# A change to a kernel

A Trainium2 kernel in Tile for eight cores. Each change is traced through the code before it is run; then its result is given, and at the end why.

## The inputs

From the reference program:

~~~python
D_MODEL = 1024
BATCH = 1
SEQ = 1024
DEPTH = 1
SB_HEADS = 8
SB_HEAD_DIM = 128
SB_WIDTH = SB_HEADS * SB_HEAD_DIM
SB_BLOCK = 128
GDN_HEADS = 8
GDN_HEAD_DIM = 128
GDN_WIDTH = GDN_HEADS * GDN_HEAD_DIM
GDN_CONV = 4
GDN_CHUNK = 64
PEER_HEADS = 8
PEER_N_KEYS = 128
PEER_N_EXPERTS = PEER_N_KEYS * PEER_N_KEYS
PEER_D_KEY = 256
PEER_HALF = PEER_D_KEY // 2
PEER_TOPK = 16
PEER_TOKEN_BLOCK = 128
IN_WIDTH = 3 * SB_WIDTH + 3 * GDN_WIDTH + GDN_WIDTH + 2 * GDN_HEADS + 2 * D_MODEL
EPS = 1e-6
kernel_name = "hybrid_stickbreak_gdn_peer_block"
_drawn_inputs = setup_float32
def setup_float32(seed: int = 0) -> dict:
    key = jax.random.key(0)
    ks = jax.random.split(key, 20)
    f32 = jnp.float32
    nrm = lambda k, shape, scale: jax.random.normal(k, shape, f32) * scale
    gain = lambda k, shape: 1.0 + 0.02 * jax.random.normal(k, shape, f32)
    dt = jnp.exp(jax.random.uniform(ks[7], (DEPTH, GDN_HEADS), f32, np.log(1e-3), np.log(1e-1)))
    return {
        "x": jax.random.normal(ks[0], (BATCH, SEQ, D_MODEL), f32),
        "mix_norm_w": gain(ks[1], (DEPTH, D_MODEL)),
        "w_in": nrm(ks[2], (DEPTH, D_MODEL, IN_WIDTH), D_MODEL ** -0.5),
        "sb_q_norm_w": gain(ks[3], (DEPTH, SB_HEAD_DIM)),
        "sb_k_norm_w": gain(ks[4], (DEPTH, SB_HEAD_DIM)),
        "gdn_conv_w": nrm(ks[5], (DEPTH, GDN_CONV, 3 * GDN_WIDTH), GDN_CONV ** -0.5),
        "gdn_a_log": jnp.log(jax.random.uniform(ks[6], (DEPTH, GDN_HEADS), f32, 1.0, 16.0)),
        "gdn_dt_bias": dt + jnp.log(-jnp.expm1(-dt)),
        "gdn_out_norm_w": gain(ks[8], (DEPTH, GDN_HEAD_DIM)),
        "w_branch_sb": nrm(ks[9], (DEPTH, SB_WIDTH, D_MODEL), SB_WIDTH ** -0.5),
        "w_branch_gdn": nrm(ks[10], (DEPTH, GDN_WIDTH, D_MODEL), GDN_WIDTH ** -0.5),
        "w_out": nrm(ks[11], (DEPTH, D_MODEL, D_MODEL), D_MODEL ** -0.5),
        "ffn_norm_w": gain(ks[12], (DEPTH, D_MODEL)),
        "peer_w_q": nrm(ks[13], (DEPTH, D_MODEL, PEER_HEADS * PEER_D_KEY), D_MODEL ** -0.5),
        "peer_keys1": nrm(ks[14], (DEPTH, PEER_HEADS, PEER_N_KEYS, PEER_HALF), PEER_HALF ** -0.5),
        "peer_keys2": nrm(ks[15], (DEPTH, PEER_HEADS, PEER_N_KEYS, PEER_HALF), PEER_HALF ** -0.5),
        "peer_u": nrm(ks[16], (DEPTH, PEER_N_EXPERTS, D_MODEL), D_MODEL ** -0.5),
        "peer_v": nrm(ks[17], (DEPTH, PEER_N_EXPERTS, D_MODEL), PEER_TOPK ** -0.5),
    }
def setup_float32(seed=0):
    import zlib
    import numpy as np
    out = dict(_drawn_inputs(seed))
    spreads = {}
    factors = {'mix_norm_w': 2.896,
     'sb_q_norm_w': 7.777,
     'sb_k_norm_w': 7.49,
     'gdn_out_norm_w': 4.96,
     'ffn_norm_w': 24.874}
    for name, (base, spread) in spreads.items():
        noise = np.random.default_rng([zlib.crc32(name.encode()), seed]).standard_normal(out[name].shape)
        drawn = base * np.exp(spread * noise) if base else spread * noise
        out[name] = __import__('jax').numpy.asarray(drawn.astype(out[name].dtype))
    for name, factor in factors.items():
        out[name] = (out[name] * factor).astype(out[name].dtype)
    return out
def setup_inputs():
    return {k: jnp.asarray(v).astype(jnp.bfloat16) for k, v in setup_float32(0).items()}
~~~

## The kernel

This version passes the check below. Parts that the changes do not touch are left out, as marked.

~~~python
import numpy as np
import ml_dtypes
import concourse.bass as bass
import concourse.tile as tile
from concourse import mybir
from contextlib import ExitStack
F32 = mybir.dt.float32
F32R = mybir.dt.float32r
BF = mybir.dt.bfloat16
I32 = mybir.dt.int32
U32 = mybir.dt.uint32
A = mybir.ActivationFunctionType
ALU = mybir.AluOpType
AX = mybir.AxisListType
ET = mybir.EngineType
S = 1024
D = 1024
P = 128
C = 128
NCH = 8
EPS = 1e-6
GROUPS = [list(range(8))]
HYPER = [(0, 1, 16), (1, 1, 8), (2, 1, 5), (3, 1, 4), (4, 1, 3), (5, 3, 2), (8, 8, 1)]
NCAND = 50
LNEXP = "natural_log_exp_and_others"
def input_shard_spec():
    ax = ("core_a", "core_b", "hbm")
    return {
        "gdn_a_log": (None, ax),
        "gdn_dt_bias": (None, ax),
        "peer_u": (None, ax, None),
        "peer_v": (None, ax, None),
    }
def _consts():
    j = np.arange(P)[:, None]
    i = np.arange(P)[None, :]
    out = [np.eye(P), (j == 0) * np.ones((P, P)), (j == 64) * np.ones((P, P)), (i >= j) * 1.0,
           np.where(j > i, -1.0, 0.0), -np.ones((P, P)), (i > j) * 1.0, np.ones((P, P))]
    for lev in range(7):
        s = 1 << lev
        out.append(((i // (2 * s) == j // (2 * s)) & ((i // s) % 2 == 1) & ((j // s) % 2 == 0)) * 1.0)
    return np.stack(out, 1).astype(ml_dtypes.bfloat16)
class Region:
    def __init__(self, mem, lo, hi):
        self.mem, self.at, self.hi, self.rings = mem, lo * 1024, hi * 1024, {}
    def take(self, shape, dt):
        n = int(np.prod(shape[1:])) * (2 if dt == BF else 4)
        o = self.at
        self.at = (o + n + 31) // 32 * 32
        assert self.at <= self.hi, (self.at, self.hi)
        return o
    def tile(self, shape, dt, name, tag=None, ring=1):
        key = tag or name
        if key not in self.rings:
            self.rings[key] = [[self.take(shape, dt) for _ in range(ring)], 0]
        r = self.rings[key]
        o = r[0][r[1] % len(r[0])]
        r[1] += 1
        return self.mem.tile(shape, dt, name=name, tag=f"{name}_{o}", offset=o)
def kernel(tc, ins, outs, dbg=None):
# ... lines 61 to 63 left out
    def dump(name, ap):
        if dbg is not None and name in dbg:
            nc.gpsimd.dma_start(out=dbg[name][tuple(slice(None) for _ in ap.shape)], in_=ap)
    with ExitStack() as top:
        mem = top.enter_context(tc.sbuf_pool(name="mem", bufs=1))
        ps = top.enter_context(tc.psum_pool(name="ps", bufs=8))
        R = lambda lo, hi: Region(mem, lo, hi)
        def bank(dt=F32, n=512):
            return ps.tile([P, n], dt, name="bk", tag="bk")
        def exchange(dst, src, **kw):
            with tc.collective(replica_groups=GROUPS, shared_outs=[dst], sems=1) as cc:
                (sem,) = cc.sems
                inc = cc.remote_dma_broadcast_einops(dst, src, remote_sem=sem, **kw)
                cc.wait_inc(sem, 16, acquire=[dst])
        H = lambda hf: slice(hf * 512, hf * 512 + 512)
# ... lines 79 to 83 left out
        XR = R(152, 198)
        WSC = R(126, 152)
        cst = nc.inline_tensor(_consts())
        cb = P0.tile([P, 15, P], BF, "cb")
        nc.sync.dma_start(out=cb[:, 0:1, :], in_=cst[:, 0:1, :])
        smr, smr2 = P0.tile([32, P], BF, "smr"), P0.tile([32, P], BF, "smr2")
        rows = lambda name: ins[name][0, :].rearrange("(k p) -> k p", p=P)
        ab16 = P0.tile([P, 8, 16], BF, "ab16")
        ad_r = P0.tile([P, 2], BF, "ad_r")
        xr = [XR.tile([P, D], BF, f"xr{t}") for t in range(8)]
        raws = {}
        order = [4096, 3072, 5120, 0, 1024, 2048, 6144]
        def load_w(off):
            raw = WSC.tile([P, 8, P], BF, "wraw", ring=3)
            nc.sync.dma_start(out=raw[:], in_=ins["w_in"][0, :, bass.ds(pid * P + off, P)].rearrange("(k p) c -> p k c", p=P))
            return raw
# ... lines 100 to 120 left out
        cf = P0.tile([P, 4, P], F32, "cf")
        selr = P0.tile([P, 2, P], F32R, "selr")
        onesr = P0.tile([P, P], F32R, "onesr")
        nonesr = P0.tile([P, P], F32R, "nonesr")
# ... lines 125 to 127 left out
        eps = P0.tile([P, 1], F32, "eps")
        one = P0.tile([P, 1], F32, "one")
        nc.vector.memset(eps[:], EPS)
        nc.vector.memset(one[:], 1.0)
        nega = P0.tile([P, 1], F32, "nega")
        xoT = P0.tile([P, 8, P], BF, "xoT")
        sgT = WD.tile([P, 16, P], F32, "sgT")
        recvo = WD.tile([P, 8, P], BF, "recvo")
        recvg = WD.tile([P, 8, 2, P], BF, "recvg")
        qn = PR.tile([P, S], F32R, "qn")
        kn = PR.tile([P, S], F32R, "kn")
        vn = PR.tile([P, 8, P], BF, "vn")
        gqk = PR.tile([P, NCH, 2, C], F32R, "gqk")
        gv = PR.tile([P, S], F32, "gv")
        zr = PR.tile([P, S], F32, "zr")
        gc = PR.tile([P, S], F32, "gc")
        beta = PR.tile([P, S], F32, "beta")
        nc.scalar.preload_act_table_set(LNEXP)
        XT = R(94, 126)
        xT = XT.tile([P, 8, S], F32R, "xT")
        LG = R(62, 94)
        MS = R(198, 206)
        ssq = P0.tile([P, 8], F32, "ssq")
        rs = P0.tile([P, 8], F32, "rs")
        rsb = MS.tile([P, S], F32, "rsb")
        nc.gpsimd.tensor_copy(cf[:, 0, :], idb)
        sm, sm2 = P0.tile([P, 8], F32, "sm"), P0.tile([P, 24], F32, "sm2")
        mw, cw = sm[:], sm2[:, 0:12].rearrange("p (j i) -> p j i", j=3)
        fw, qw, kw_, gow = sm2[:, 12:20], sm2[:, 20:21], sm2[:, 21:22], sm2[:, 22:23]
        ad = P0.tile([P, 2], F32, "ad")
        ab = P0.tile([P, 8, 2], BF, "ab")
        def load_x(t, on_act):
            b = bank(BF, 1024)
            for k in range(8):
                nc.tensor.transpose(b[:, k * P:(k + 1) * P], xr[t][:, k * P:(k + 1) * P], idb)
            (nc.scalar.copy if on_act else nc.vector.tensor_copy)(xT[:, :, t * P:(t + 1) * P], b[:].rearrange("p (k c) -> p k c", k=8))
        def sq_x(t):
            jk = WSC.tile([P, D], BF, "jk")
            nc.scalar.activation(out=jk[:], in_=xr[t][:], func=A.Square, accum_out=ssq[:, t:t + 1])
        def rs_of(hf):
            s4 = slice(hf * 4, hf * 4 + 4)
            nc.scalar.activation(out=rs[:, s4], in_=ssq[:, s4], func=A.Ln, scale=1.0 / D, bias=eps[:])
            nc.scalar.activation(out=rs[:, s4], in_=rs[:, s4], func=A.Exp, scale=-0.5)
        def rsb_of(hf):
            b = bank()
            for i in range(4):
                nc.tensor.matmul(b[:, i * P:(i + 1) * P], lhsT=rs[:, hf * 4 + i:hf * 4 + i + 1].to_broadcast([P, P]), rhs=idf, start=True, stop=True)
            nc.scalar.copy(rsb[:, H(hf)], b[:])
        def project(w, hf):
            b = bank()
            for k in range(8):
                nc.tensor.matmul(b[:], lhsT=w[:, k, :], rhs=xT[:, k, H(hf)], start=(k == 0), stop=(k == 7))
            return b
        def conv_diag(j):
            dg = GP.tile([P, 4, P], F32R, "dg", ring=2)
            nc.gpsimd.tensor_tensor(out=dg[:], in0=idf.unsqueeze(1).to_broadcast([P, 4, P]), in1=cw[:, j, :].unsqueeze(2).to_broadcast([P, 4, P]), op=ALU.mult)
            return dg
        def scaled_w(off, pieces=1):
            raw = raws.pop(off)
            w = WSC.tile([P, 8, P], F32R, "wsc", ring=3)
            n = 8 // pieces
            for i in range(pieces):
                kk = slice(i * n, i * n + n)
                nc.gpsimd.tensor_tensor(out=w[:, kk], in0=raw[:, kk], in1=mw[:, kk].unsqueeze(2).to_broadcast([P, n, P]), op=ALU.mult)
            i = order.index(off) + 3
            if i < len(order):
                raws[order[i]] = load_w(order[i])
            return w
        GP = R(184, 198)
        HT = R(24, 28)
        ga = XR.tile([P, S], F32, "ga")
        ge = XR.tile([P, S], F32, "ge")
        G = XR.tile([P, S], F32R, "G")
        hTf = WSC.tile([P, 8, P], F32, "hTf")
        hTh = HT.tile([P, 8, P], BF, "hTh")
        ev = lambda dst, hf, b: nc.vector.tensor_tensor(out=dst, in0=b[:], in1=rsb[:, H(hf)], op=ALU.mult)
        def padded():
            gp = GP.tile([P, S + 4], F32R, "gp", ring=2)
            nc.gpsimd.memset(gp[:, 0:4].bitcast(F32), 0.0)
            return gp
        def ev_pad(gp, hf, b):
            ev(gp[:, 4 + hf * 512:4 + hf * 512 + 512], hf, b)
# ... lines 210 to 224 left out
        wab = WSC.tile([P, 8, P], F32R, "wsc", ring=3)
# ... lines 226 to 258 left out
        def conv(j, gp, dg, sl):
            for hf in range(2):
                b = bank()
                for i in range(4):
                    nc.tensor.matmul(b[:], lhsT=dg[:, i, :], rhs=gp[:, 1 + i + hf * 512:1 + i + hf * 512 + 512], start=(i == 0), stop=(i == 3))
                nc.scalar.activation(out=sl[:, H(hf)], in_=b[:], func=A.Silu)
        sl1, sl0 = LG.tile([P, S], F32, "sl1"), LG.tile([P, S], F32, "sl0")
# ... lines 266 to 278 left out
        rst = MS.tile([P, S], BF, "rst")
# ... lines 280 to 291 left out
        qraw, kraw = [LG.tile([P, S], F32, "qraw", ring=2) for _ in range(2)]
        vT = MS.tile([P, S], BF, "vT")
        def sb_ev(raw, w):
            for hf in range(2):
                ev(raw[:, H(hf)], hf, project(w, hf))
# ... lines 297 to 303 left out
        PB = R(152, 198)
        cols = PB.tile([P, 4, 8], F32, "cols")
        gb = PB.tile([16, C], F32, "gb")
# ... lines 307 to 311 left out
        def norm_sq(src, on_pool=False):
            sq = LG.tile([P, S], F32R, "sq", ring=2)
            if on_pool:
                nc.gpsimd.tensor_tensor(out=sq[:], in0=src, in1=src, op=ALU.mult)
            else:
                nc.scalar.activation(out=sq[:], in_=src, func=A.Square)
            return sq
        def norm(sq, src, dst, wcol, scale_in, view=lambda a: a):
            bs = [bank(), bank()]
            for hf in range(2):
                nc.tensor.matmul(bs[hf][:], lhsT=onesr[:], rhs=sq[:, H(hf)], start=True, stop=True)
            norm_tail(bs, src, dst, wcol, scale_in, view)
        def norm_r(bs, scale_in):
            r = LG.tile([P, S], F32, "rr", ring=2)
            for hf in range(2):
                nc.scalar.activation(out=r[:, H(hf)], in_=bs[hf][:], func=A.Ln, scale=scale_in, bias=eps[:])
            nc.scalar.activation(out=r[:], in_=r[:], func=A.Exp, scale=-0.5)
            return r
        def norm_tail(bs, src, dst, wcol, scale_in, view=lambda a: a):
            r = norm_r(bs, scale_in)
            nc.vector.scalar_tensor_tensor(out=dst, in0=view(src), scalar=wcol, in1=view(r[:]), op0=ALU.mult, op1=ALU.mult)
        DT = PB.tile([P, 8, C], F32, "DT")
        egr = PB.tile([P, 8, C], F32, "egr")
        qe = PB.tile([P, 8, C], F32, "qe")
# ... lines 336 to 349 left out
        DTb = PB.tile([P, 8, C], F32, "DTb")
# ... lines 351 to 369 left out
        qws = P0.tile([P, 1], F32, "qws")
        nc.vector.tensor_scalar(out=qws[:], in0=qw, scalar1=P ** -0.5, scalar2=kw_, op0=ALU.mult, op1=ALU.mult)
        att = PB.tile([P, 8, C], F32, "att")
        nlt = PB.tile([P, 8, C], BF, "nlt")
        kbe = PB.tile([P, 8, P], F32, "kbe")
        kwt = PB.tile([P, 8, P], F32, "kwt")
        vb = PB.tile([P, 8, P], F32, "vb")
        pair = {}
        def gdn_pair(c2):
            b = pair[c2] = bank()
            for i in range(2):
                c = c2 * 2 + i
                nc.tensor.matmul(b[:, i * 256:(i + 1) * 256], lhsT=gqk[:, c, 0, :], rhs=gqk[:, c, :, :], start=True, stop=True)
        def gdn_nlt(c2):
            cs = slice(c2 * 2, c2 * 2 + 2)
            bv = pair[c2][:].rearrange("p (c q t) -> p c q t", c=2, q=2)
            nc.vector.scalar_tensor_tensor(out=nlt[:, cs, :], in0=bv[:, :, 0, :], scalar=-1.0, in1=DTb[:, cs, :], op0=ALU.mult, op1=ALU.mult)
        def gdn_att(c2):
            cs = slice(c2 * 2, c2 * 2 + 2)
            bv = pair[c2][:].rearrange("p (c q t) -> p c q t", c=2, q=2)
            nc.vector.tensor_tensor(out=att[:, cs, :], in0=bv[:, :, 1, :], in1=DT[:, cs, :], op=ALU.mult)
        def gdn_nat(c2):
            b = bank()
            for i in range(2):
                c = c2 * 2 + i
                nc.tensor.transpose(b[:, i * 256:i * 256 + P], gqk[:, c, 0, :].bitcast(F32), idf)
                nc.tensor.transpose(b[:, i * 256 + P:(i + 1) * 256], gv[:, c * C:(c + 1) * C], idf)
            for i in range(2):
                c = c2 * 2 + i
                kk, vv = b[:, i * 256:i * 256 + P], b[:, i * 256 + P:(i + 1) * 256]
                nc.vector.tensor_scalar(out=kbe[:, c, :], in0=kk, scalar1=cols[:, 2, c:c + 1], scalar2=None, op0=ALU.mult)
                nc.scalar.mul(out=kwt[:, c, :], in_=kk, mul=DT[:, c, C - 1:C])
                nc.scalar.mul(out=vb[:, c, :], in_=vv, mul=cols[:, 1, c:c + 1])
        PBS, MS2 = R(126, 152), R(198, 206)
        osb = PBS.tile([P, S], BF, "osb")
        geo = lambda c, j: (max(512 * c, P * j), 512 * (c + 1) - max(512 * c, P * j))
        sbs, zs_, obs, as_ = {}, {}, {}, {}
        def z_mm(c, j):
            t0, n = geo(c, j)
            z = zs_[c, j] = bank()
            nc.tensor.matmul(z[:, :n], lhsT=kn[:, j * P:(j + 1) * P], rhs=qn[:, t0:t0 + n], start=True, stop=True)
        def z_clip(c, j):
            t0, n = geo(c, j)
            zc = MS2.tile([P, 512], F32, "zc", ring=2)
            nc.vector.tensor_scalar(out=zc[:, :n], in0=zs_[c, j][:, :n], scalar1=40.0, scalar2=None, op0=ALU.min)
            zs_[c, j] = zc
        def z_logs(c, j):
            t0, n = geo(c, j)
            zc = zs_[c, j]
            e = PBS.tile([P, 512], F32, "sbe", ring=2)
            o = P if t0 == P * j else 0
            sp = PBS.tile([P, 512], BF, "sp1", ring=3) if c else PBS.tile([P, n], BF, f"sp0{j}")
            m = PBS.tile([P, 512], BF, "ms1", ring=3) if c else PBS.tile([P, n], BF, f"ms0{j}")
            nc.scalar.activation(out=e[:, :n], in_=zc[:, :n], func=A.Exp)
            if n > o:
                nc.scalar.activation(out=sp[:, o:n], in_=e[:, o:n], func=A.Ln, bias=one[:])
            nc.scalar.activation(out=e[:, :n], in_=e[:, :n], func=A.Ln, bias=one[:])
            sp, m = sp[:, :n], m[:, :n]
            nc.gpsimd.tensor_tensor(out=m, in0=zc[:, :n], in1=e[:, :n], op=ALU.subtract)
            if o:
                nc.gpsimd.tensor_tensor(out=sp[:, :P], in0=e[:, :P], in1=m_strict, op=ALU.mult)
            sbs[c, j] = (sp, m)
            if j:
                tl = tails[c, j - 1] = PBS.tile([P, 512], F32R, "tl", ring=4)
                if j == 4 * c + 3:
                    nc.gpsimd.tensor_copy(tl[:, :n], sp)
                else:
                    nn = geo(c, j + 1)[1]
                    nc.gpsimd.tensor_tensor(out=tl[:, n - nn:n], in0=sp[:, n - nn:n], in1=tails[c, j][:, :nn], op=ALU.add)
                    if nn < n:
                        nc.gpsimd.tensor_copy(tl[:, :n - nn], sp[:, :n - nn])
        tails = {}
        def p_sum(c, j):
# ... lines 443 to 448 left out
            if j < nj - 1:
                tt, nn = geo(c, j + 1)
                nc.tensor.matmul(pb[:, tt - t0:n], lhsT=nonesr[:], rhs=tails[c, j][:, :nn], start=False, stop=True)
            a = as_[c, j] = MS2.tile([P, 512], BF, "sba", ring=3)
            nc.scalar.activation(out=a[:, :n], in_=pb[:, :n], func=A.Exp)
            if t0 == P * j:
                nc.gpsimd.tensor_tensor(out=a[:, :P], in0=a[:, :P], in1=m_strict, op=ALU.mult)
        def p_out(c, j):
            nj = 4 * c + 4
            if j == nj - 1:
                obs[c] = bank()
            t0, n = geo(c, j)
            nc.tensor.matmul(obs[c][:, t0 - 512 * c:], lhsT=vn[:, j, :], rhs=as_[c, j][:, :n], start=(j == nj - 1), stop=(j == 0), skip_group_check=True)
            if j == 0:
                nc.vector.tensor_copy(osb[:, H(c)], obs[c][:])
        elast = PB.tile([P, 8, 1], F32, "elast")
        tps, ttps, Ts, TTs, nls = {}, {}, {}, {}, {}
        flat = lambda t: t[:].rearrange("p c t -> p (c t)")
        def masked(g, l, eng):
            nls[g, l] = nl = PB.tile([P, 4, C], BF, f"nl{g}", ring=2)
            eng.tensor_tensor(out=nl[:], in0=nlt[:, g * 4:g * 4 + 4, :], in1=lmask(l).unsqueeze(1).to_broadcast([P, 4, C]), op=ALU.mult)
        def solve_init(g):
            masked(g, 0, nc.vector)
            TTs[g] = PB.tile([P, 4, C], BF, f"TT{g}")
            nc.vector.tensor_tensor(out=TTs[g][:], in0=nls[g, 0][:], in1=idb.unsqueeze(1).to_broadcast([P, 4, C]), op=ALU.add)
            tps[g], ttps[g] = bank(), bank()
            for i in range(4):
                nc.tensor.matmul(tps[g][:, i * C:(i + 1) * C], lhsT=TTs[g][:, i, :], rhs=idb, start=(i == 0), stop=True, skip_group_check=True)
            nc.tensor.matmul(ttps[g][:], lhsT=idb, rhs=flat(TTs[g]), start=True, stop=True, skip_group_check=True)
            Ts[g] = PB.tile([P, 4, C], BF, f"T{g}")
            nc.scalar.copy(flat(Ts[g]), tps[g][:])
        WG = R(62, 86)
        wgs = []
        def load_gates():
            n = len(wgs)
            if n < 4:
                wg = WG.tile([P, 8, 512], BF, "wg", ring=3)
                nc.sync.dma_start(out=wg[:], in_=ins["w_in"][0, :, 7184 + n * 512:7184 + (n + 1) * 512].rearrange("(k p) c -> p k c", p=P))
                wgs.append(wg)
        for n in range(3):
            load_gates()
        U = R(94, 126)
        uTs = [U.tile([P, 8, 1024], BF, "uT0")]
        UR, UR2, UR3 = R(110, 126), R(38, 46), R(198, 206)
        urs = []
        def u_load(ring):
            j = len(urs)
            if j < 16:
                ur = (UR if j < 8 else UR2 if j < 12 else UR3).tile([P, D], BF, "ur", ring=ring)
                nc.sync.dma_start(out=ur[:], in_=ins["peer_u"][0, j * P:(j + 1) * P, :])
                urs.append(ur)
        for _ in range(8):
            u_load(8)
        u_done = [0]
        def u_steps(m, eng=None):
            for j in range(u_done[0], u_done[0] + m):
                b = bank(BF, 1024)
                for k in range(8):
                    nc.tensor.transpose(b[:, k * P:(k + 1) * P], urs[j][:, k * P:(k + 1) * P], idb)
                dst, src = uTs[j // 8][:, :, (j % 8) * P:(j % 8 + 1) * P], b[:].rearrange("p (k e) -> p k e", k=8)
                if eng == "both":
                    nc.scalar.copy(dst[:, 0:4], src[:, 0:4])
                    nc.vector.tensor_copy(dst[:, 4:8], src[:, 4:8])
                elif eng == "act" or (eng is None and j % 2):
                    nc.scalar.copy(dst, src)
                else:
                    nc.vector.tensor_copy(dst, src)
            u_done[0] += m
        gate_mm = [(n, i, k) for n in range(4) for i in range(4) for k in range(8)]
        gbk = {}
        def gates(m):
            for _ in range(min(m, len(gate_mm))):
                n, i, k = gate_mm.pop(0)
                if (i, k) == (0, 0):
                    gbk[n] = bank()
                nc.tensor.matmul(gbk[n][:, i * P:(i + 1) * P], lhsT=wgs[n][:, k, i * P:(i + 1) * P], rhs=hTh[:, k, :], start=(k == 0), stop=(k == 7))
                if (i, k) == (3, 7):
                    load_gates()
                    nc.scalar.copy(sgT[:, n * 4:n * 4 + 4, :].rearrange("p a t -> p (a t)"), gbk[n][:])
        bz = project(wz, 0)
        r_q = norm_r(bq, 1.0 / P)
        for c2 in range(4):
# ... lines 531 to 547 left out
        ev(zr[:, H(1)], 1, bz)
        nc.scalar.activation(out=egr[:], in_=ck(gc[:]), func=A.Exp)
        nc.gpsimd.tensor_tensor(out=kn[:], in0=kraw[:], in1=r_k[:], op=ALU.mult)
        nc.gpsimd.tensor_tensor(out=qe[:], in0=gqk[:, :, 1, :].bitcast(F32), in1=egr[:], op=ALU.mult)
        zl = [(c, j) for c in range(2) for j in reversed(range(4 * c + 4))]
        sums, outs_ = list(zl), list(zl)
        def do_sum():
            if sums:
                p_sum(*sums.pop(0))
        def do_out():
            if len(outs_) > len(sums) + (1 if sums else 0):
                p_out(*outs_.pop(0))
        for l in range(1, 7):
            Aa = {}
            for g in range(2):
# ... lines 563 to 565 left out
                Aa[g] = PB.tile([P, 4, C], BF, f"Aa{g}")
                nc.vector.tensor_copy(flat(Aa[g]), ap_[:])
            if l < 6:
                for g in range(2):
                    masked(g, l + 1, nc.vector)
            gates(8 if l > 1 else 0)
            for g in range(2):
                for i in range(4):
                    nc.tensor.matmul(ttps[g][:, i * C:(i + 1) * C], lhsT=Aa[g][:, i, :], rhs=TTs[g][:, i, :], start=False, stop=True, skip_group_check=True)
                if l < 6:
                    for i in range(4):
                        nc.tensor.matmul(tps[g][:, i * C:(i + 1) * C], lhsT=TTs[g][:, i, :], rhs=Aa[g][:, i, :], start=False, stop=True, skip_group_check=True)
                    Ts[g] = PB.tile([P, 4, C], BF, f"T{g}")
                    nc.scalar.copy(flat(Ts[g]), tps[g][:])
                    TTs[g] = PB.tile([P, 4, C], BF, f"TT{g}")
                    (nc.scalar.copy if g else nc.vector.tensor_copy)(flat(TTs[g]), ttps[g][:])
            if l < 5:
                gdn_nat(l - 1)
            else:
                for k in zl[2 * l - 10:2 * l - 8]:
                    z_mm(*k)
                    z_clip(*k)
                    z_logs(*k)
            gates(8 if l > 1 else 0)
            if l == 1:
                nc.vector.tensor_copy(elast[:], egr[:, :, C - 1:C])
# ... lines 592 to 598 left out
        WBR = R(62, 94)
        wb = []
        def load_branches():
            for nm in ("w_branch_sb", "w_branch_gdn"):
                wb.append(WBR.tile([P, 8, D], BF, nm))
                wload(nc.sync, wb[-1][:], nm)
        wload = lambda eng, dst, name: eng.dma_start(out=dst, in_=ins[name][0].rearrange("(k p) c -> p k c", p=P))
        zs1 = [k for k in zl if k[0]]
        def do_z():
            if zs1:
                k = zs1.pop(0)
                z_mm(*k)
                z_clip(*k)
                z_logs(*k)
        for _ in range(4):
            u_load(4)
        TTf = PB.tile([P, 8, C], F32, "TTf", tag="DTb")
        nkc = PB.tile([P, 8, C], F32, "nkc", tag="egr")
        for g in range(2):
            cs = slice(g * 4, g * 4 + 4)
            nc.vector.tensor_copy(TTf[:, cs, :].rearrange("p c t -> p (c t)"), ttps[g][:])
        do_z()
        do_sum()
        for g in range(2):
            cs = slice(g * 4, g * 4 + 4)
            b = bank()
            for i in range(4):
# ... lines 626 to 628 left out
        oT = PB.tile([P, S], F32, "oT", tag="DT")
        sq = PR.tile([P, S], F32R, "sqo", tag="gc")
        r = PR.tile([P, S], F32, "ro", tag="beta")
        og = PB.tile([P, 2, S], BF, "og", tag="kbe")
        su = PR.tile([P, S], F32, "su", tag="gv")
        def z_silu(hf):
            nc.vector.tensor_scalar(out=su[:, H(hf)], in0=zr[:, H(hf)], scalar1=-1.0, scalar2=40.0, op0=ALU.mult, op1=ALU.min)
            nc.scalar.activation(out=su[:, H(hf)], in_=su[:, H(hf)], func=A.Exp)
            nc.scalar.activation(out=su[:, H(hf)], in_=su[:, H(hf)], func=A.Ln, bias=one[:])
        def gdn_sq(h):
            nc.scalar.activation(out=sq[:, h], in_=oT[:, h], func=A.Square)
        def gdn_var(h):
            n = h.stop - h.start
            b = bank()
            nc.tensor.matmul(b[:, :n], lhsT=onesr[:], rhs=sq[:, h], start=True, stop=True)
            nc.scalar.activation(out=r[:, h], in_=b[:, :n], func=A.Ln, scale=1.0 / P, bias=eps[:])
        def gdn_scale(h):
            nc.vector.scalar_tensor_tensor(out=r[:, h], in0=r[:, h], scalar=-0.5, in1=su[:, h], op0=ALU.mult, op1=ALU.subtract)
            nc.scalar.activation(out=r[:, h], in_=r[:, h], func=A.Exp)
        def gdn_out2(h):
            nc.vector.tensor_tensor(out=r[:, h], in0=r[:, h], in1=zr[:, h], op=ALU.mult)
            nc.vector.scalar_tensor_tensor(out=oT[:, h], in0=oT[:, h], scalar=gow, in1=r[:, h], op0=ALU.mult, op1=ALU.mult)
            nc.scalar.copy(og[:, 0, h], oT[:, h])
            nc.vector.tensor_tensor(out=og[:, 1, h], in0=oT[:, h], in1=og[:, 0, h], op=ALU.subtract)
        st = None
        s1, s2, s3 = slice(0, 512), slice(512, 896), slice(896, 1024)
        for c in range(8):
            vbk = bank()
            nc.tensor.matmul(vbk[:, :P], lhsT=TTf[:, c, :], rhs=vb[:, c, :], start=True, stop=(c == 0))
            do_out()
            if c:
                nc.tensor.matmul(vbk[:, :P], lhsT=nkc[:, c, :], rhs=st[:], start=False, stop=True)
            gates(6)
            vnew = PB.tile([P, P], F32, "vnew", ring=2)
            nc.vector.tensor_copy(vnew[:], vbk[:, :P])
            ob = bank()
            if c:
                nc.tensor.matmul(ob[:, :C], lhsT=st[:], rhs=qe[:, c, :], start=True, stop=False)
            do_sum()
            if c < 7:
                sb_ = bank()
                nc.tensor.matmul(sb_[:, :P], lhsT=kwt[:, c, :], rhs=vnew[:], start=True, stop=True)
                st2 = MS2.tile([P, P], F32, "st2", ring=2)
                if c:
                    nc.vector.scalar_tensor_tensor(out=st2[:], in0=st[:], scalar=elast[:, c, :], in1=sb_[:, :P], op0=ALU.mult, op1=ALU.add)
                else:
                    nc.vector.tensor_copy(st2[:], sb_[:, :P])
            nc.tensor.matmul(ob[:, :C], lhsT=vnew[:], rhs=att[:, c, :], start=(c == 0), stop=True)
            nc.scalar.copy(oT[:, c * C:(c + 1) * C], ob[:, :C])
            do_z()
            gates(6)
            if c in (1, 2, 7):
                do_sum()
            do_out()
            if c == 3:
                gates(128)
                load_branches()
            if c == 4:
                gdn_sq(s1)
            if c == 5:
                gdn_var(s1)
            if c == 6:
                gdn_scale(s1)
                gdn_sq(s2)
            if c == 7:
                gdn_sq(s3)
                gdn_var(s2)
                gdn_out2(s1)
            if c in (1, 2):
                z_silu(c - 1)
            u_steps(1, "dve")
            if c == 7:
                uTs.append(U.tile([P, 8, 1024], BF, "uT1"))
            if c < 7:
                st = st2
        do_out()
        do_sum()
        gdn_var(s3)
        gdn_scale(s2)
        u_steps(1, "act")
        while sums or outs_:
            do_sum()
            do_out()
        gdn_scale(s3)
        gdn_out2(s2)
        gdn_out2(s3)
        dump("osb", osb[:])
        dump("oT", oT[:])
        region_b.__exit__(None, None, None)
        nc.scalar.activation(out=sgT[:], in_=sgT[:], func=A.Sigmoid)
        nc.scalar.preload_act_table_set(LNEXP)
        exchange(recvo[:], osb[:], rearrange="R p (S t) -> S p R t")
        exchange(recvg[:], og[:], rearrange="R p a (S t) -> S p R a t")
        WOR = R(126, 146)
        wo = WOR.tile([P, 8, D], BF, "wo")
        for _ in range(4):
            u_load(4)
        wload(nc.sync, wo[:], "w_out")
        keysT = WOR.tile([P, 8, 2, P], BF, "keysT")
        KR = R(146, 150)
        krs = []
        for nm in ("peer_keys1", "peer_keys2"):
            kr = KR.tile([P, 8, P], BF, "kr", ring=2)
            nc.sync.dma_start(out=kr[:], in_=ins[nm][0].rearrange("h n d -> n h d"))
            krs.append(kr)
        WQ = R(152, 184)
        wqs = [WQ.tile([P, 8, 512], BF, f"wq{q4}") for q4 in range(4)]
        for q4 in range(2):
            nc.sync.dma_start(out=wqs[q4][:], in_=ins["peer_w_q"][0][:, q4 * 512:(q4 + 1) * 512].rearrange("(k p) c -> p k c", p=P))
        HA = R(28, 44)
        hall = HA.tile([P, 2, 8, 8, 64], BF, "hall")
        PD1, PD2 = R(46, 62), R(184, 198)
        mT = PD1.tile([P, 8, P], F32, "mT")
        mh = PD1.tile([P, 8, P], BF, "mh")
        ml = PD1.tile([P, 8, P], BF, "ml")
        x2T = R(22, 26).tile([P, 8, P], F32, "x2T")
        u_steps(1)
        for src, w, parts in ((0, wb[0], 1), (1, wb[1], 2)):
            if src:
                u_steps(3)
                for q4 in range(2, 4):
                    nc.sync.dma_start(out=wqs[q4][:], in_=ins["peer_w_q"][0][:, q4 * 512:(q4 + 1) * 512].rearrange("(k p) c -> p k c", p=P))
            for g in range(2):
                b = bank()
                for i in range(4):
                    n = g * 4 + i
                    for k in range(8):
                        for a in range(parts):
                            rhs = recvo[:, k, :] if src == 0 else recvg[:, k, a, :]
                            nc.tensor.matmul(b[:, i * P:(i + 1) * P], lhsT=w[:, k, n * P:(n + 1) * P], rhs=rhs, start=(k == 0 and a == 0), stop=(k == 7 and a == parts - 1))
                ks = slice(g * 4, g * 4 + 4)
                bv = b[:].rearrange("p (k t) -> p k t", k=4)
                if src == 0:
                    nc.vector.tensor_tensor(out=mT[:, ks, :], in0=bv, in1=sgT[:, ks, :], op=ALU.mult)
                else:
                    t_ = PD1.tile([P, 4, P], F32, "mt", tag=f"mt{g}")
                    nc.vector.tensor_tensor(out=t_[:], in0=bv, in1=sgT[:, 8 + g * 4:12 + g * 4, :], op=ALU.mult)
                    nc.vector.tensor_tensor(out=mT[:, ks, :], in0=mT[:, ks, :], in1=t_[:], op=ALU.add)
                    nc.scalar.copy(mh[:, ks, :], mT[:, ks, :])
                    nc.vector.tensor_tensor(out=ml[:, ks, :], in0=mT[:, ks, :], in1=mh[:, ks, :], op=ALU.subtract)
        dump("mT", mT[:])
        u_steps(1)
        sq2 = PD2.tile([P, 8, P], BF, "sq2")
        for g in range(2):
            b = bank()
            for i in range(4):
                n = g * 4 + i
                for k in range(8):
                    nc.tensor.matmul(b[:, i * P:(i + 1) * P], lhsT=wo[:, k, n * P:(n + 1) * P], rhs=mh[:, k, :], start=(k == 0), stop=False)
                    nc.tensor.matmul(b[:, i * P:(i + 1) * P], lhsT=wo[:, k, n * P:(n + 1) * P], rhs=ml[:, k, :], start=False, stop=(k == 7))
            ks = slice(g * 4, g * 4 + 4)
            nc.vector.tensor_tensor(out=x2T[:, ks, :], in0=b[:].rearrange("p (k t) -> p k t", k=4), in1=xoT[:, ks, :], op=ALU.add)
            nc.scalar.activation(out=sq2[:, ks, :], in_=x2T[:, ks, :], func=A.Square)
        dump("x2T", x2T[:])
        b = bank()
        for k in range(8):
            nc.tensor.matmul(b[:, :P], lhsT=onesb, rhs=sq2[:, k, :], start=(k == 0), stop=(k == 7))
        rs2 = PD2.tile([P, P], F32, "rs2")
        nc.scalar.activation(out=rs2[:], in_=b[:, :P], func=A.Ln, scale=1.0 / D, bias=eps[:])
        nc.scalar.activation(out=rs2[:], in_=rs2[:], func=A.Exp, scale=-0.5)
        x2w = PD1.tile([P, 8, P], F32, "x2w", tag="mT")
        hh = PD1.tile([P, 2, 8, 64], BF, "hh")
        nc.vector.tensor_tensor(out=x2w[:], in0=x2T[:], in1=fw.unsqueeze(2).to_broadcast([P, 8, P]), op=ALU.mult)
        for sd in range(2):
            b3 = bank(BF, 1024)
            for h in range(8):
                nc.tensor.transpose(b3[:, h * P:(h + 1) * P], krs[sd][:, h, :], idb)
            nc.scalar.copy(keysT[:, :, sd, :], b3[:].rearrange("p (h n) -> p h n", h=8))
        u_steps(1, "act")
        tk = lambda ap, f: ap[:, :, f * 64:(f + 1) * 64]
        rsf = lambda f: rs2[:, f * 64:(f + 1) * 64].unsqueeze(1).to_broadcast([P, 8, 64])
# ... lines 800 to 802 left out
        SC = R(14, 22).tile([P, 16, P], F32, "SC")
        qq = []
        def score(g):
            b2 = bank()
            for i in range(4):
                row = g * 4 + i
                for a in range(2):
                    nc.tensor.matmul(b2[:, i * P:(i + 1) * P], lhsT=qq[g][a][:, i * P:(i + 1) * P], rhs=keysT[:, row // 2, row % 2, :], start=(a == 0), stop=(a == 1))
            nc.scalar.copy(SC[:, g * 4:g * 4 + 4, :].rearrange("p a n -> p (a n)"), b2[:])
        for g in range(4):
            b = bank()
# ... lines 814 to 816 left out
            qh = PD2.tile([P, 512], BF, "qh", ring=2)
            ql = PD2.tile([P, 512], BF, "ql", ring=2)
            nc.scalar.copy(qh[:], b[:])
            nc.vector.tensor_tensor(out=ql[:], in0=b[:], in1=qh[:], op=ALU.subtract)
            qq.append((qh, ql))
            if g:
                score(g - 1)
        u_steps(1, "act")
        score(3)
        dump("SC", SC[:])
        GAR = R(62, 94)
        GA = GAR.tile([P, 16, 2, 8, 64], BF, "GA")
        def act_tile(f, j):
            b = bank()
            for k in range(8):
                nc.tensor.matmul(b[:], lhsT=uTs[j // 8][:, k, (j % 8) * P:(j % 8 + 1) * P], rhs=hall[:, f, :, k, :], start=(k == 0), stop=(k == 7))
            nc.scalar.activation(out=GA[:, j, f].rearrange("p r t -> p (r t)"), in_=b[:], func=A.Gelu)
        acts = [(f, j) for f in range(2) for j in range(16)]
        NA1, NA2 = 14, 24
        for f, j in acts[:NA1]:
            act_tile(f, j)
        TK = R(126, 142)
        v16 = TK.tile([P, 16, 16], F32, "v16")
        i16 = TK.tile([P, 16, 16], U32, "i16")
        for row in range(16):
            s2 = TK.tile([P, P], F32, "s2", ring=2)
            nc.vector.max(out=v16[:, row, 0:8], in_=SC[:, row, :])
            nc.vector.max_index(out=i16[:, row, 0:8], in_max=v16[:, row, 0:8], in_values=SC[:, row, :])
            nc.vector.match_replace(out=s2[:], in_to_replace=v16[:, row, 0:8], in_values=SC[:, row, :], imm_value=-3e38)
            nc.vector.max(out=v16[:, row, 8:16], in_=s2[:])
            nc.vector.max_index(out=i16[:, row, 8:16], in_max=v16[:, row, 8:16], in_values=s2[:])
        idx = TK.tile([P, 8, 2, 16], F32, "idx")
        nc.vector.tensor_copy(idx[:].rearrange("p h s i -> p (h s) i"), i16[:])
        nc.vector.tensor_scalar(out=idx[:, :, 0, :], in0=idx[:, :, 0, :], scalar1=128.0, scalar2=None, op0=ALU.mult)
        vv = v16[:].rearrange("p (h s) i -> p h s i", s=2)
        cand = TK.tile([P, 8, NCAND], F32, "cand")
        pay = TK.tile([P, 8, NCAND], F32, "pay")
# ... lines 854 to 860 left out
        topv = TK.tile([P, 8, 16], F32, "topv")
        for h in range(8):
            c2 = TK.tile([P, NCAND], F32, "c2", ring=2)
# ... lines 864 to 867 left out
        sel = TK.tile([P, 8, NCAND], F32, "sel")
        nc.vector.tensor_tensor(out=sel[:], in0=cand[:], in1=bc(topv[:, :, 15:16]), op=ALU.is_ge)
        gt = TK.tile([P, 8, NCAND], F32, "gt")
# ... lines 871 to 873 left out
        zs = TK.tile([P, 8], F32, "zs")
# ... lines 875 to 877 left out
        gi = TK.tile([P, 8, NCAND], I32, "gi")
        nc.vector.tensor_scalar(out=gi[:], in0=gt[:], scalar1=float(2 ** 20 - 1), scalar2=None, op0=ALU.mult)
        g1 = TK.tile([P, 8, NCAND], I32, "g1")
        g0 = TK.tile([P, 8, NCAND], I32, "g0")
        nc.vector.tensor_scalar(out=g1[:], in0=gi[:], scalar1=10, scalar2=None, op0=ALU.logical_shift_right)
        nc.vector.tensor_scalar(out=g0[:], in0=gi[:], scalar1=1023, scalar2=None, op0=ALU.bitwise_and)
        SG = R(14, 22)
        ex = SG.tile([P, 2, 8, 16], F32, "ex")
        for f, g_ in ((0, g1), (1, g0)):
            key = TK.tile([P, 8, NCAND], F32, "key", tag=("gt", "gi")[f])
            nc.vector.scalar_tensor_tensor(out=key[:], in0=pay[:], scalar=1024.0, in1=g_[:], op0=ALU.mult, op1=ALU.add)
            nc.vector.scalar_tensor_tensor(out=key[:], in0=key[:], scalar=1.0, in1=sel[:], op0=ALU.add, op1=ALU.mult)
            for h in range(8):
                c2 = TK.tile([P, NCAND], F32, "c2", ring=2)
# ... lines 892 to 894 left out
        exi = SG.tile([P, 2, P], I32, "exi")
        nc.vector.tensor_scalar(out=exi[:], in0=ex[:].rearrange("p f h k -> p f (h k)"), scalar1=-1.0, scalar2=None, op0=ALU.add)
        ti = SG.tile([P, 4, P], I32, "ti")
# ... lines 898 to 900 left out
        tf = SG.tile([P, 3, P], F32, "tf")
# ... lines 902 to 907 left out
        eT = SG.tile([P, 3, P], BF, "eT")
# ... lines 909 to 914 left out
        for j in range(16):
            vj = (V1 if j < 9 else V2).tile([P, D], BF, f"v{j}")
            nc.sync.dma_start(out=vj[:], in_=ins["peer_v"][0, j * P:(j + 1) * P, :])
            vt.append(vj)
        IO = R(146, 150)
        iot = IO.tile([P, P, 16], BF, "iot")
        nc.gpsimd.iota(iot[:], pattern=[[1, P], [0, 16]], base=0, channel_multiplier=0, allow_small_or_imprecise_dtypes=True)
        OHR = R(126, 142)
        WSR = R(198, 206)
        WRR = R(152, 184)
        wr = [WRR.tile([P, 8, 16, 32], BF, f"wr{q}") for q in range(4)]
        FR, PRR, FO = R(94, 104), R(36, 46), R(28, 36)
        FIN = (R(110, 126), R(126, 142))
        rest = list(acts[NA2:])
        def onehots(u):
            tq = slice(u * 16, u * 16 + 16)
            oh = [OHR.tile([P, P, 16], BF, f"oh{e}", ring=2) for e in range(2)]
            for e in range(2):
                nc.vector.tensor_tensor(out=oh[e][:], in0=iot[:], in1=eT[:, e, tq].unsqueeze(1).to_broadcast([P, P, 16]), op=ALU.is_equal)
            nc.vector.tensor_tensor(out=oh[0][:], in0=oh[0][:], in1=eT[:, 2, tq].unsqueeze(1).to_broadcast([P, P, 16]), op=ALU.mult)
            return oh
        def scatter(u, oh, ws):
            for t4 in range(4):
                b = bank()
                for i in range(4):
                    t = t4 * 4 + i
                    nc.tensor.matmul(b[:, i * P:(i + 1) * P], lhsT=oh[1][:, :, t], rhs=oh[0][:, :, t], start=True, stop=True)
                o = (u % 2) * 16 + t4 * 4
                nc.scalar.copy(ws[:, :, o:o + 4], b[:].rearrange("p (t e) -> p e t", t=4))
        def weigh(q):
            f, t0 = q // 2, (q % 2) * 32
            for j in range(16):
                g_ = GA[:, j, f, :, t0:t0 + 32]
                nc.vector.tensor_tensor(out=g_, in0=g_, in1=wr[q][:, :, j, :], op=ALU.mult)
        def scatter_half(u, ws, fill):
            oh = onehots(u)
            fill()
            scatter(u, oh, ws)
            if u % 2:
                q = u // 2
                exchange(wr[q][:], ws[:], rearrange="R p (S j) t -> S p R j t")
        def partial(part, d2, q, k0):
            f, t0 = q // 2, (q % 2) * 32
            b = bank()
            for dd in range(2):
                d = d2 * 2 + dd
                for j in range(16):
                    nc.tensor.matmul(b[:, dd * 256:(dd + 1) * 256], lhsT=vt[j][:, d * P:(d + 1) * P], rhs=GA[:, j, f, :, t0:t0 + 32], start=(j == 0), stop=(j == 15))
            nc.scalar.copy(part[:, d2 * 2 - k0:d2 * 2 + 2 - k0, :].rearrange("p a t -> p (a t)"), b[:])
        def send(part, nk):
            prec = PRR.tile([P, 8, nk, 32], BF, "prec", ring=2)
            exchange(prec[:], part[:], rearrange="R p k (S t) -> S p R k t")
            return prec
        def finish(prec, q, k0, nk):
# ... lines 969 to 972 left out
            fo = FO.tile([P, nk, 32], BF, "fo", ring=2)
# ... lines 974 to 977 left out
            ft = FO.tile([32, nk * P], BF, "ft", ring=2)
# ... lines 979 to 981 left out
            fin = FIN[(q + k0 // 4) % 2].tile([32, 8, nk * P], BF, "fin")
            exchange(fin[:], ft[:], repeat="R p d -> S p R d")
            nc.sync.dma_start(out=out[0].rearrange("(r q i) d -> q i r d", q=4, i=32)[q][:, :, k0 * P:(k0 + nk) * P], in_=fin[:])
        def some_acts():
            for _ in range(2):
                act_tile(*rest.pop(0))
        for q in range(2):
            ws = WSR.tile([P, P, 32], BF, "ws")
# ... lines 990 to 994 left out
        for q in range(3):
            part = FR.tile([P, 8, 256], BF, "part", ring=2)
            if q < 2:
                ws = WSR.tile([P, P, 32], BF, "ws")
# ... lines 999 to 1007 left out
        half = [FR.tile([P, 4, 256], BF, "part", ring=2) for _ in range(2)]
# ... lines 1009 to 1017 left out
~~~

## The check

Each version is built for the chip and then run in the instruction-level simulator with its race detector on. The run must end, and the outputs must be finite and agree with the reference within bounds. A version can fail by a data race, a semaphore race, a deadlock, NaN or inf, wrong values, a read of memory that it has not written, or a refusal by the build. The simulator fills memory that was never written with NaN and refuses most reads of bytes that still belong to an earlier tile. Tile gives a tile its slot at its first write; tiles of one tag take their slots in the order in which the code first writes them, while other ready work may be reordered; a deadlock over slots is found when the kernel is built.

## Change 1, to the kernel above

~~~diff
--- before.py
+++ after.py
@@ -516,6 +516,10 @@
             u_done[0] += m
         gate_mm = [(n, i, k) for n in range(4) for i in range(4) for k in range(8)]
         gbk = {}
+        def gate_sigmoid(n):
+            g_ = sgT[:, n * 4:n * 4 + 4, :]
+            nc.vector.tensor_scalar(out=g_, in0=g_, scalar1=1e30, scalar2=1.0, op0=ALU.min, op1=ALU.add)
+            nc.vector.reciprocal(g_, g_)
         def gates(m):
             for _ in range(min(m, len(gate_mm))):
                 n, i, k = gate_mm.pop(0)
@@ -524,7 +528,7 @@
                 nc.tensor.matmul(gbk[n][:, i * P:(i + 1) * P], lhsT=wgs[n][:, k, i * P:(i + 1) * P], rhs=hTh[:, k, :], start=(k == 0), stop=(k == 7))
                 if (i, k) == (3, 7):
                     load_gates()
-                    nc.scalar.copy(sgT[:, n * 4:n * 4 + 4, :].rearrange("p a t -> p (a t)"), gbk[n][:])
+                    nc.scalar.activation(out=sgT[:, n * 4:n * 4 + 4, :].rearrange("p a t -> p (a t)"), in_=gbk[n][:], func=A.Exp, scale=-1.0)
         bz = project(wz, 0)
         r_q = norm_r(bq, 1.0 / P)
         for c2 in range(4):
@@ -612,6 +616,10 @@
                 z_logs(*k)
         for _ in range(4):
             u_load(4)
+        WOA, WOR = R(190, 198), R(126, 146)
+        wo_ = [WOA.tile([P, 4, D], BF, "woa")]
+        w_o = ins["w_out"][0].rearrange("(k p) c -> p k c", p=P)
+        nc.sync.dma_start(out=wo_[0][:], in_=w_o[:, 0:4])
         TTf = PB.tile([P, 8, C], F32, "TTf", tag="DTb")
         nkc = PB.tile([P, 8, C], F32, "nkc", tag="egr")
         for g in range(2):
@@ -619,6 +627,7 @@
             nc.vector.tensor_copy(TTf[:, cs, :].rearrange("p c t -> p (c t)"), ttps[g][:])
         do_z()
         do_sum()
+        do_z()
         for g in range(2):
             cs = slice(g * 4, g * 4 + 4)
             b = bank()
@@ -651,16 +660,20 @@
             nc.scalar.copy(og[:, 0, h], oT[:, h])
             nc.vector.tensor_tensor(out=og[:, 1, h], in0=oT[:, h], in1=og[:, 0, h], op=ALU.subtract)
         st = None
-        s1, s2, s3 = slice(0, 512), slice(512, 896), slice(896, 1024)
+        s1, s2, s3 = slice(0, 512), slice(512, 768), slice(768, 1024)
         for c in range(8):
             vbk = bank()
             nc.tensor.matmul(vbk[:, :P], lhsT=TTf[:, c, :], rhs=vb[:, c, :], start=True, stop=(c == 0))
             do_out()
             if c:
                 nc.tensor.matmul(vbk[:, :P], lhsT=nkc[:, c, :], rhs=st[:], start=False, stop=True)
+            if c == 7:
+                gdn_var(s2)
             gates(6)
             vnew = PB.tile([P, P], F32, "vnew", ring=2)
             nc.vector.tensor_copy(vnew[:], vbk[:, :P])
+            if c == 7:
+                gdn_scale(s2)
             ob = bank()
             if c:
                 nc.tensor.matmul(ob[:, :C], lhsT=st[:], rhs=qe[:, c, :], start=True, stop=False)
@@ -675,14 +688,19 @@
                     nc.vector.tensor_copy(st2[:], sb_[:, :P])
             nc.tensor.matmul(ob[:, :C], lhsT=vnew[:], rhs=att[:, c, :], start=(c == 0), stop=True)
             nc.scalar.copy(oT[:, c * C:(c + 1) * C], ob[:, :C])
-            do_z()
-            gates(6)
-            if c in (1, 2, 7):
-                do_sum()
-            do_out()
+            if c < 7:
+                if c in (0, 1, 6):
+                    do_sum()
+                do_z()
+                gates(6)
+                do_out()
             if c == 3:
                 gates(128)
                 load_branches()
+            if c in (1, 2):
+                z_silu(c - 1)
+            if 2 < c < 7:
+                gate_sigmoid(c - 3)
             if c == 4:
                 gdn_sq(s1)
             if c == 5:
@@ -690,40 +708,32 @@
             if c == 6:
                 gdn_scale(s1)
                 gdn_sq(s2)
-            if c == 7:
-                gdn_sq(s3)
-                gdn_var(s2)
-                gdn_out2(s1)
-            if c in (1, 2):
-                z_silu(c - 1)
-            u_steps(1, "dve")
-            if c == 7:
-                uTs.append(U.tile([P, 8, 1024], BF, "uT1"))
             if c < 7:
+                u_steps(1, "dve")
                 st = st2
+        gdn_sq(s3)
         do_out()
-        do_sum()
         gdn_var(s3)
-        gdn_scale(s2)
+        gdn_out2(s1)
+        do_out()
+        gdn_out2(s2)
+        do_out()
+        assert not sums and not outs_
+        gdn_scale(s3)
+        gdn_out2(s3)
         u_steps(1, "act")
-        while sums or outs_:
-            do_sum()
-            do_out()
-        gdn_scale(s3)
-        gdn_out2(s2)
-        gdn_out2(s3)
+        uTs.append(U.tile([P, 8, 1024], BF, "uT1"))
         dump("osb", osb[:])
         dump("oT", oT[:])
         region_b.__exit__(None, None, None)
-        nc.scalar.activation(out=sgT[:], in_=sgT[:], func=A.Sigmoid)
-        nc.scalar.preload_act_table_set(LNEXP)
         exchange(recvo[:], osb[:], rearrange="R p (S t) -> S p R t")
         exchange(recvg[:], og[:], rearrange="R p a (S t) -> S p R a t")
-        WOR = R(126, 146)
-        wo = WOR.tile([P, 8, D], BF, "wo")
         for _ in range(4):
             u_load(4)
-        wload(nc.sync, wo[:], "w_out")
+        wo_.append(WOR.tile([P, 4, D], BF, "wob"))
+        gate_dma = WOR.tile([1, 16], BF, "gate_dma")
+        nc.sync.dma_start(out=gate_dma[:], in_=recvg[0:1, 0, 0, 0:16])
+        nc.sync.dma_start(out=wo_[1][:], in_=w_o[:, 4:8])
         keysT = WOR.tile([P, 8, 2, P], BF, "keysT")
         KR = R(146, 150)
         krs = []
@@ -774,8 +784,8 @@
             for i in range(4):
                 n = g * 4 + i
                 for k in range(8):
-                    nc.tensor.matmul(b[:, i * P:(i + 1) * P], lhsT=wo[:, k, n * P:(n + 1) * P], rhs=mh[:, k, :], start=(k == 0), stop=False)
-                    nc.tensor.matmul(b[:, i * P:(i + 1) * P], lhsT=wo[:, k, n * P:(n + 1) * P], rhs=ml[:, k, :], start=False, stop=(k == 7))
+                    nc.tensor.matmul(b[:, i * P:(i + 1) * P], lhsT=wo_[k // 4][:, k % 4, n * P:(n + 1) * P], rhs=mh[:, k, :], start=(k == 0), stop=False)
+                    nc.tensor.matmul(b[:, i * P:(i + 1) * P], lhsT=wo_[k // 4][:, k % 4, n * P:(n + 1) * P], rhs=ml[:, k, :], start=False, stop=(k == 7))
             ks = slice(g * 4, g * 4 + 4)
             nc.vector.tensor_tensor(out=x2T[:, ks, :], in0=b[:].rearrange("p (k t) -> p k t", k=4), in1=xoT[:, ks, :], op=ALU.add)
             nc.scalar.activation(out=sq2[:, ks, :], in_=x2T[:, ks, :], func=A.Square)
~~~

### Trace

1. The diff, hunk by hunk.
 - `gate_sigmoid(n)` is new: two vector ops in place on `sgT[:, 4n:4n+4]`.
 - The evacuation in `gates` becomes `A.Exp` with `scale=-1.0`, from bank `gbk[n]` into `sgT`.
 - `WOA = R(190, 198)` gets tile `woa`, [P,4,1024] BF, loaded by `nc.sync.dma_start` before the `TTf` copy. `WOR` moves up.
 - One more `do_z()` comes before the `nkc` loop.
 - `s2`, `s3` become 512:768 and 768:1024. `gdn_var(s2)` moves earlier in trip c = 7, and `gdn_scale(s2)` moves inside it.
 - In the c loop, the extra `do_sum` moves ahead of `do_z` for c in (0, 1, 6). The `gate_sigmoid` calls are added. `u_steps(1, "dve")` moves under `if c < 7`.
 - The tail is reordered, with an assert. `uT1` is appended after `u_steps(1, "act")`.
 - The Sigmoid and its table preload go. `wob` and `gate_dma` are taken from `WOR`.
 - The output matmuls read `wo_[k // 4][:, k % 4, ...]`.

2. Gates. Do all four `sgT` groups exist before `gate_sigmoid`? At c = 3 `gate_mm` is empty by the end of `gates(128)`, and only then does `gate_sigmoid(0)` run, with n = 0..3 at c = 3..6. Exp(-z), min 1e30, plus 1, reciprocal is the sigmoid. Operands are SBUF F32 on VectorE, and ScalarE reads PSUM. The Trainium skill places exp and ln together in `natural_log_exp_and_others`, so Exp needs no other set. Closed.

3. Counts of z, sum and out. `zl` has 4 + 8 = 12 entries, and the l loop does z 1 to 4. Lines 592 to 598 are left out; the printed calls alone make up the old total of sums, 1 + 8 + 3 = 12, so none is assumed there.
 - Before the loop: z5, sum1, z6.
 - c = 0: sum2, sum3, z7, out1. c = 1: out2, sum4, sum5, z8, out3.
 - c = 2: out4, sum6, z9, out5. c = 3: no out at the top (7 > 7 is false), sum7, z10, out6.
 - c = 4: sum8, z11, out7. c = 5: sum9, z12, out8.
 - c = 6: sum10, sum11, out9. c = 7: out10, sum12. Tail: out11, out12, nothing.
 The assert holds, and each z precedes its sum.

4. Rings of those tiles. `sp1`/`ms1` have ring 3: z8 reuses z5's slot, and sum5 stands before z8; z12 needs sum9, also before it. `tl` has ring 4: z6 writes the fifth tail, in the slot of the first, `tails[0, 2]`, whose last reader is p_sum(0, 2) = sum2, later in the code. Is that a cycle? The printed matmul of sum2 reads `tails[0, 2]`, and nothing printed makes it need z6's tail; its bank comes after banks written by PE from `TTf`, `kbe` and `vb`. The Pool write can wait while that other work proceeds. No cycle follows from the printed lines, though p_sum is partly left out. `sba`, ring 3: sum11 reuses sum8's slot, and out8 came before. Closed.

5. `woa`'s bytes. `R(190, 198)` is 8192 bytes, and the tile is 4*1024*2 = 8192, so it fills 190K to 198K. `PB = R(152, 198)` covers the same range, from PB offset 38912 to 47104. Which PB tiles lie there? The printed takes in order:
 - `cols` 128, `gb` 512: 640.
 - `DT`, `egr`, `qe`, `DTb`: 4 * 4096, giving 17024.
 - `att` 4096: 21120. `nlt` 2048: 23168.
 - `kbe`, `kwt`, `vb`: 3 * 4096, giving 35456. `elast` 32: 35488.
 - `nl0`, `nl1`, ring 2 of 1024 each: 39584.
 - `TT0/1`, `T0/1`: 4 * 1024, giving 43680. `Aa0/1`: 45728.
 - `vnew`, ring 2 of 512: 45728 to 46752.
 Left-out takes can only push this up, and `take` allows at most 47104. `TTf`, `nkc`, `oT` and `og` reuse the offsets of `DTb`, `egr`, `DT` and `kbe`. So `nl1` in part, `TT`, `T`, `Aa` and both `vnew` slots lie inside `woa`.

6. Are those tiles dead when `woa` is written? `nl`, `TT`, `T` and `Aa` have their last printed readers in l = 6; `ttps` is PSUM. They release, and the `woa` DMA can then start. `vnew` does not fit that: it is first written inside the c loop, after the DMA in code, by `nc.vector.tensor_copy(vnew[:], vbk[:, :P])`, at c = 0 up to c = 7.

7. When does `woa` release? Its readers are the matmuls with `lhsT=wo_[k // 4][...]` for k = 0..3, with `rhs=mh[:, k, :]` or `rhs=ml[:, k, :]`. `mh` comes from `mT`, which takes `recvg`, sent from `og`, which `gdn_out2` makes from `oT`. `oT[:, c*C:(c+1)*C]` is copied from `ob`, whose last matmul has `lhsT=vnew[:]`. So `vnew` waits for the bytes of `woa`, `woa` waits for its matmuls, and those wait for `vnew`. This is a cycle.

8. Could a reordering escape it? The `woa` DMA depends on the DRAM input and on the l = 6 tiles being free, and stands earlier in the code than any `vnew` write. The first `vnew` needs also the `TTf` copy and the `vbk` matmul. Even if the first `vnew` went first, each is freed after its `kwt` and `att` matmuls, and the next needs `st2` from that; a `woa` write in such a gap blocks the rest. Only holding `woa` until after c = 7 would avoid it, and no printed line orders that.

9. Expert transposes. Old `u_steps`: 8 in the loop, 1 "act", then 1 + 3 + 1 + 1 + 1 = 7, in all 16, which matches the 16 rows of `urs`. New: 7 for c = 0..6, 1 "act", then 7, in all 15. A left-out call cannot make up the difference, because with one the old version would index `urs[16]`. So j = 15 is never transposed, and `uTs[1][:, :, 896:1024]` is never written. `act_tile(f, 15)` reads it as `lhsT`. This is a certain read of unwritten bytes at run time, a second fault, provided the kernel builds. `uT1` itself is appended after j = 7, ahead of j = 8, so its indices are sound.

10. GDN slices. `gdn_sq(s2)` at c = 6 reads oT 512:768, written at c = 4 and 5. `gdn_sq(s3)` follows c = 7. `su` halves are made at c = 1 and 2, before `gdn_scale`. Each slice gets sq, var, scale, out2 in that order. Closed.

11. `wob` and `gate_dma`. `WOR` holds 8192 + 32 + 4096 of 20480 bytes. `gate_dma` reads `recvg`, whose exchange ends in `cc.wait_inc(sem, 16, acquire=[dst])`. w_out rows k = 4..7 go to `wo_[1]`, index k % 4. `PD2`'s second `ql` slot reaches 190.5K, but is first written after the `woa` matmuls. Correct in place.

12. Weighing. The slot cycle between `woa` and `vnew` is met when the kernel is built, on any schedule that places `woa`'s early DMA in code order. The missing sixteenth transpose is certain, but is met only by a kernel that runs. The forecast is a deadlock over slots, with the unwritten read behind it.

Verdict before the run: it deadlocks (chance of passing: 2 in 100).

### Result

The version deadlocked.

~~~text
concourse.bass_interp.DeadlockException: Deadlock detected!
Tile vnew_1238 (needed by I-1239, InstTensorCopy from kernel.py::674) is waiting for a slot of tag 'vnew_201376' of pool 'mem' (bufs=1); live tiles on the bytes of that tag's free slots: woa_1173.
Tile w_branch_sb_1473 (needed by I-1474, InstDMACopy from kernel.py::609) is waiting for a slot of tag 'w_branch_sb_63488' of pool 'mem' (bufs=1); live tiles on the bytes of that tag's free slots: wg_929.
If tiles on the same bytes must be live at the same time, give one of them other bytes, for example with offset= or a larger ring window.
Core 0, ins I-1249, InstMatmult from kernel.py::683 deadlocked waiting for instruction I-1239, InstTensorCopy from kernel.py::674 to complete in instruction I-1249
Core 0, ins I-1251, InstTensorCopy from kernel.py::688 deadlocked waiting for instruction I-1249, InstMatmult from kernel.py::683 to complete in instruction I-1251
Core 0, ins I-1251, InstTensorCopy from kernel.py::688 deadlocked waiting for instruction I-1239, InstTensorCopy from kernel.py::674 to start in instruction I-1251
Core 0, ins I-1252, InstMatmult from kernel.py::689 deadlocked waiting for instruction I-1239, InstTensorCopy from kernel.py::674 to complete in instruction I-1252
Core 0, ins I-1252, InstMatmult from kernel.py::689 deadlocked waiting for instruction I-1249, InstMatmult from kernel.py::683 to start in instruction I-1252
Core 0, ins I-1253, InstTensorCopy from kernel.py::690 deadlocked waiting for instruction I-1252, InstMatmult from kernel.py::689 to complete in instruction I-1253
Core 0, ins I-1253, InstTensorCopy from kernel.py::690 deadlocked waiting for instruction I-1249, InstMatmult from kernel.py::683 to start in instruction I-1253
Core 0, ins I-1255, InstMatmult from kernel.py::447 deadlocked waiting for instruction I-1252, InstMatmult from kernel.py::689 to start in instruction I-1255
[cut]
~~~

## Trying a fix

Steps 5 to 7 found it: `vnew_1238` waits on tag `vnew_201376`, 45728 bytes into `PB`, and `woa_1173` holds 190K to 198K. The `w_branch_sb_1473` wait on `wg_929` follows, behind stalled gate matmuls. The message is cut. Step 9's missing sixteenth transpose is mended too.

~~~diff
--- before.py
+++ after.py
@@ -617,5 +617,5 @@
         for _ in range(4):
             u_load(4)
-        WOA, WOR = R(190, 198), R(126, 146)
+        WOA, WOR = R(188, 196), R(126, 146)
         wo_ = [WOA.tile([P, 4, D], BF, "woa")]
         w_o = ins["w_out"][0].rearrange("(k p) c -> p k c", p=P)
@@ -753,5 +753,5 @@
         ml = PD1.tile([P, 8, P], BF, "ml")
         x2T = R(22, 26).tile([P, 8, P], F32, "x2T")
-        u_steps(1)
+        u_steps(2)
         for src, w, parts in ((0, wb[0], 1), (1, wb[1], 2)):
             if src:
~~~

The tag offset confirms the space total: `nl`, `TT`, `T` and `Aa` fill bytes 191136 to 201376, and `woa` now takes 192512 to 200704, clear of `vb`, `elast` and `vnew`. In `PD2`, only `qh` and `ql` overlap it, written after its matmuls. `u_steps(2)` does rows 8 and 9, already loaded, and restores the count of 16 and every later position. Left-out takes from `PD2` and faults that the deadlock hid remain the risk; a pass is likely. Chance of passing: 88 in 100.

The patched version passed the check.

The run confirms both hunks together, on the simulator only, as the patched version was not run on a chip; neither hunk was tested alone. The patch removes the slot cycle: `woa` keeps its early load and no longer shares a byte with `vnew`. The sixteenth transpose moves from the c loop to the steps after the exchanges.

## Why change 1 failed

Of tiles placed by offset that overlap, Tile keeps the first writes in program order, each waiting for the last use of the tiles written earlier on its bytes. A tile whose readers need a later tile on its bytes therefore never frees them. Before the change `w_out` was loaded into the region of 126K to 146K after the c loop. For the second fault: every row that `act_tile` reads must first be transposed into `uTs`.

On a chip. The build stops while the instructions are being ordered, so no program exists and nothing reaches a chip.

The trace in hindsight. The forecast was right, and steps 5 to 7 decided it; the tag confirms the total of step 5.

Step 5 is false in "`nl1` in part, `TT`, `T`, `Aa`": `solve_init` takes `nl`, `TT` and `T` for one g before the other. With g = 0 first, `TT0` ends at offset 38560, below 38912, so it is outside; `T0` (38560 to 39584) is the partial one, and `nl1` (39584 to 41632) is wholly inside. The calls are left out, so that g order is likely, not shown; the other order swaps the names. The total 45728 stands.

Step 6 is false where it gives `nl` and `T` printed readers in l = 6: the last printed read of `nl` is in `solve_init`, and `T` has no printed reader. Its conclusion about `vnew` does not rest on this.

Step 9's second fault was never reached by a run, because the build stopped first; its count follows from the printed lines, and the patched version makes all 16 transposes. That version's pass also settles step 4's doubt over the `tl` ring, which rested partly on left-out lines of `p_sum`.

To carry over. When a load is moved earlier into a hand-placed region, compare its byte range with every tile first written after it in the code, and check whether any reader of the loaded tile depends on one of those that overlap it.
